# A change to a kernel

A Trainium2 kernel in raw Bass. Each change is traced through the code before it is run; then its result is given, and at the end why.

## The inputs

From the reference program:

~~~python
D_MODEL = 1024
BATCH = 1
SEQ = 256
DEPTH = 2
DN_ALPHA = (2.0 * DEPTH) ** 0.25
DN_BETA = (8.0 * DEPTH) ** -0.25
LN_EPS = 1e-5
NEG_INF = -1e30
D_FF = 256 * ((8 * D_MODEL // 3 + 255) // 256)
MACARON_WEIGHT = 0.5
CONV_CH = D_MODEL
CONV_WIDTH = 31
SSM_D_INNER = D_MODEL
SSM_HEAD_DIM = 64
SSM_HEADS = SSM_D_INNER // SSM_HEAD_DIM
SSM_GROUPS = 4
SSM_HEADS_PER_GROUP = SSM_HEADS // SSM_GROUPS
SSM_STATE = 128
SSM_CONV_WIDTH = 4
SSM_CHUNK = 256
SSM_CONV_DIM = SSM_D_INNER + 2 * SSM_GROUPS * SSM_STATE
NSA_HEAD_DIM = 64
NSA_HEADS = D_MODEL // NSA_HEAD_DIM
NSA_KV_HEADS = 4
NSA_GQA = NSA_HEADS // NSA_KV_HEADS
CMP_LEN = 32
CMP_STRIDE = 16
CMP_HIDDEN = 2 * NSA_HEAD_DIM
SEL_BLOCK = 64
N_SELECT = 16
WINDOW = 512
Q_BLOCK = 64
FORCED_SCORE = 1e4
ROPE_THETA = 10000.0
N_BRANCH = 3
A_IN = 2 * CONV_CH
B_IN = 2 * SSM_D_INNER + 2 * SSM_GROUPS * SSM_STATE + SSM_HEADS
C_IN = NSA_HEADS * NSA_HEAD_DIM + 6 * NSA_KV_HEADS * NSA_HEAD_DIM + 3 * NSA_HEADS
def setup_inputs(seed=0):
    out = dict(first_inputs(seed))
    for name, value in second_inputs(seed + 1).items():
        if name != "x":
            out[name + "_2"] = value
    return out
def setup_inputs(seed=0):
    import zlib
    import numpy as np
    out = dict(_drawn_inputs(seed))
    spreads = {}
    factors = {'ada_b': 8.0,
     'conv_a_b': 8.0,
     'norm_a_g': 8.0,
     'norm_a_b': 8.0,
     'ssm_conv_b': 8.0,
     'ssm_a_log': 2.668,
     'ssm_d': 6.433,
     'ssm_norm_w': 8.0,
     'cmp_pe_k': 8.0,
     'cmp_pe_v': 8.0,
     'cmp_k_w1': 8.0,
     'cmp_k_w2': 8.0,
     'cmp_v_w1': 4.925,
     'cmp_v_w2': 4.173,
     'norm_mix_2': 3.054,
     'att_q_norm_2': 8.0,
     'att_k_norm_2': 8.0,
     'att_sinks_2': 61.792,
     'm_head_norm_2': 7.019}
    for name, (base, spread) in spreads.items():
        noise = np.random.default_rng([zlib.crc32(name.encode()), seed]).standard_normal(out[name].shape)
        drawn = base * np.exp(spread * noise) if base else spread * noise
        out[name] = __import__('jax').numpy.asarray(drawn.astype(out[name].dtype))
    for name, factor in factors.items():
        out[name] = (out[name] * factor).astype(out[name].dtype)
    return out
~~~

## The kernel

This version passes the check below. Parts that the changes do not touch are left out, as marked.

~~~python
from contextlib import ExitStack
import numpy as np
import concourse.bass as bass
from concourse import mybir
F32 = mybir.dt.float32
F32R = mybir.dt.float32r
BF16 = mybir.dt.bfloat16
ALU = mybir.AluOpType
ACT = mybir.ActivationFunctionType
AX = mybir.AxisListType.X
P = 128
S = 256
D = 1024
ND = D // P
DEPTH = 2
RING = 9
# ... lines 17 to 21 left out
TAPS_A, TAPS_B = 31, 4
# ... lines 23 to 78 left out
    at, out = 0, {}
# ... lines 80 to 96 left out
    con = np.zeros((P, CON["all"]), f)
# ... lines 98 to 115 left out
    for par in range(2):
# ... lines 117 to 150 left out
class Modulation:
    def __init__(self, sem):
        self.landed = [sem(f"ada_landed{k}") for k in range(ND)]
        self.used, self.summed, self.columns = sem("ada_used"), sem("ada_summed"), sem("ada_columns")
        self.rows, self.mixed = sem("ada_rows"), sem("ada_mixed")
    def group(self, l, stage, it=0):
        return l * 9 + 2 + 3 * stage + it
# ... lines 158 to 160 left out
    def __init__(self, per_layer, landed, done, base=0):
        self.n, self.landed, self.done, self.base = per_layer, landed, done, base
# ... lines 163 to 187 left out
def memory(nc, ctx):
# ... lines 189 to 203 left out
    eb = sb("eb", 2048)
    cmp_, cmp_parts = typed_twice("cmp", 2048)
# ... lines 206 to 211 left out
    ac, acr = typed_twice("ac", ND * S)
# ... lines 213 to 225 left out
    m.con = sb("con", CON["all"])
    m.con_of = lambda name, n=P, at=0: m.con[:, CON[name] + at:CON[name] + at + n]
    m.conb = sb("conb", max(CON1["all"], CON2["all"]))
    m.par = sb("par", PAR1["all"])
    m.cvec = sb("cvec", 16)
    m.mod = sb("mod", 72)
    m.sc1 = sb("sc1", 24)
    m.raw = sb("raw", 24)
    m.raw_moved = sb("raw_moved", 16)
    m.zero = sb("zero", 512, BF16)
# ... lines 236 to 242 stand in the diff
    m.hid, m.hidlo = tiles(pt[:, 768:1536], 3), tiles(ptr[:, 768:1536], 3)
    m.hidhi = tiles(ptr[:, 1536:2304], 3)
    m.apad = tiles(ap_[:], ND)
    m.merged = tiles(ap_[:, 0:ND * S], ND)
    m.ac = tiles(ac[:], ND)
    m.oT = m.ac
# ... lines 249 to 252 left out
    m.pcmp = cmp_[:, 0:1024].rearrange("p (a h n) -> p a h n", a=2, h=16)
    m.ptc = cmp_[:, 1024:2048].rearrange("p (g t) -> p g t", g=4)
# ... lines 255 to 272 left out
    m.sums = small[:, 444:452].rearrange("p (b r) -> p b r", b=2)
    m.fac = small[:, 452:460].rearrange("p (b r) -> p b r", b=2)
    m.esink = small[:, 460:468].rearrange("p (b r) -> p b r", b=2)
    m.aexp = small[:, 468:469]
    m.dtw = kv[0:16, 0:1280].rearrange("p (k t) -> p k t", k=5)
# ... lines 278 to 285 left out
    m.dtraw = pt[0:16, 1536:1792]
# ... lines 287 to 289 left out
    m.mm = pt[:, 768:1536].rearrange("p (b t) -> p b t", b=2)
# ... lines 291 to 312 left out
    m.ps = ctx.enter_context(nc.psum_tensor("ps", [P, 8, 512], F32))
    return m
def chunk_of(m, i):
    at = ((m.first + i) % RING) * 1024
# ... lines 317 to 320 left out
    at = ((m.first + i) % HIGH) * 1024
    return m.high[:, at:at + 1024]
def low_of(m, i):
    at = ((m.first + i) % RING) * 1024
    return m.low[:, at:at + 1024]
def product3(mm, out, m, i, k, xh, xl, start, stop, cols=(0, P), **kw):
    a, b = k * P + cols[0], k * P + cols[1]
    hi, lo = high_of(m, i)[:, a:b], low_of(m, i)[:, a:b]
    mm(out, hi, xh, start=start, stop=False, **kw)
    mm(out, hi, xl, start=False, stop=False, **kw)
    return mm(out, lo, xh, start=False, stop=stop, **kw)
def product3_tokens(mm, out, m, i, k, xh, xl, start, stop, cols=(0, P)):
    a, b = k * P + cols[0], k * P + cols[1]
    hi, lo = high_of(m, i)[:, a:b], low_of(m, i)[:, a:b]
    mm(out, xh, hi, start=start, stop=False)
    mm(out, xl, hi, start=False, stop=False)
    return mm(out, xh, lo, start=False, stop=stop)
def two(ps, bank, a=0, n=256):
    return ps[:, bank, a:a + 2 * n].rearrange("p (n t) -> p n t", n=2)
def stream_weights(sp, m, source, stream):
    def load(c, it=0):
        src = source[bass.ds(c + it * RING, 1)].rearrange("a p n -> (a p) n")
        slot = stream.slot(0, c)
        sp.wait_ge(stream.done, stream.done_value(0, c - RING, it))
        sp.dma_start(m.ring[:, slot * 1024:(slot + 1) * 1024], src).then_inc(stream.landed[slot], 16)
    whole = DEPTH * stream.n // RING
    with sp.Fori(0, whole) as it:
        for c in range(RING):
            load(c, it)
    for c in range(whole * RING, DEPTH * stream.n):
        load(c)
def column_sums(t, mm, m, ada, s):
    t.wait_ge(ada.summed, s + 1)
    for j in range(8):
        last = mm(m.ps[:, 7, j:j + 1], m.ada_acc[:, j * P:(j + 1) * P], m.con_of("ones", 1), start=True, stop=True)
    last.then_inc(ada.columns, 1)
def modulation_rows(t, mm, m, ada, g):
    for k in range(ND):
        t.wait_ge(ada.landed[k], 16 * (g + 1))
        c = m.cvec[:, k:k + 1].to_broadcast([P, 32])
# ... lines 361 to 372 stand in the diff
    landed, done = stream.landed, stream.done
    mm = nc.tensor.matmul
    def layer(l):
        m.first = stream.first(l)
        at = lambda name, k: l * SIGNALS1[name] + k
# ... lines 378 to 390 left out
        def accumulate_ones(bank, src, signal, k0, ones):
            for n in range(ND):
                t.wait_ge(sem[signal], at(signal, k0 + n + 1))
                last = mm(ps[:, bank, 0:S], ones, src[:, n], start=n == 0, stop=n == ND - 1)
            return last
        def layer_norm(at, src, sq, mu_bank, var_bank, resid_k):
            accumulate_ones(mu_bank, src, resid_k[0], resid_k[1], con("mean")).then_inc(sem["mu"], 1)
# ... lines 398 to 400 left out
        def ffn(q, cb):
# ... lines 402 to 405 left out
            def up(i, f, fk):
                for c in range(2):
                    t.wait_ge(sem["lo"], at("lo", 2 * NF * q + 2 * fk + c + 1))
# ... lines 409 to 412 left out
            def up_first(i):
                t.wait_ge(sem["lo"], at("lo", 2 * NF * q + 2))
# ... lines 415 to 431 left out
            with t.Fori(0, 3) as it:
                for j in range(6):
                    up(cb + 2 + 3 * j, 1 + j, 6 * it + 1 + j)
                    if j == 5:
                        column_sums(t, mm, m, ada, ada.summed_group(l, q, it))
                    down(cb + 4 + 3 * j, j, 6 * it + j)
            for f in range(19, NF):
                up(cb + 3 * f - 1, f, f)
                down(cb + 3 * f + 1, f - 1, f - 1)
# ... lines 441 to 446 stand in the diff
            if n >= 4:
                t.wait_ge(sem["glu"], at("glu", n - 3))
            elif n == 3:
# ... lines 450 to 457 left out
                        if k == ND - 1:
                            last.then_inc(done, 1)
# ... lines 460 to 470 stand in the diff
                t.wait_ge(sem["glu"], at("glu", n + 5))
            else:
# ... lines 473 to 483 stand in the diff
        for a in range(2):
            for k in range(ND):
# ... lines 486 to 492 left out
        for n in range(8):
            t.wait_ge(sem["copied"], at("copied", 10 + n))
            project(C_Q + 2 * n, ps[:, unit(j), 0:S]).then_inc(done, 1)
            project(C_Q + 2 * n + 1, ps[:, unit(j), S:2 * S]).then_inc(done, 1)
            j += 1
            if n == 3:
                t.wait_ge(sem["aconv"], at("aconv", 4))
                accumulate_ones(0, m.ac, "aconv", 0, con("mean")).then_inc(sem["mu"], 1)
        rms(1, m.sq_a, 1)
        for b in range(2):
            t.wait_ge(sem["copied"], at("copied", 18 + b))
            for c in range(2):
# ... lines 505 to 525 left out
        def out_product(i, out, src):
            t.wait_ge(landed[stream.slot(l, i)], landed_at(i))
# ... lines 528 to 535 left out
        for b in range(2):
            for g in range(4):
                t.wait_ge(sem["rope"], at("rope", 4 * b + g + 1))
                src = m.kraw[:, b, g // 2]
# ... lines 540 to 544 left out
        for b in range(2):
            t.wait_ge(sem["kpe"], at("kpe", b + 1))
            for c in range(2):
                i = C_CK + 2 * b + c
                t.wait_ge(landed[stream.slot(l, i)], landed_at(i))
# ... lines 550 to 573 left out
        ident16 = m.con[0:16, CON["ident"]:CON["ident"] + 16]
        t.wait_ge(sem["gelu"], at("gelu", 1))
        t.wait_ge(sem["dtv"], at("dtv", 1))
# ... lines 577 to 582 stand in the diff
        t.wait_ge(sem["dttc"], at("dttc", 1))
        tri, ones = con("tri"), con("ones")
        adt = [m.dtt[:, 32:48], m.dtt[:, 48:64]]
        b = unit(j)
        mm(ps[:, b, 0:16], tri, adt[0], start=True, stop=True)
        mm(ps[:, b, 16:32], ones, adt[0], start=True, stop=False)
# ... lines 589 to 592 left out
        for h in range(4):
            if h == 0:
                t.wait_ge(sem["kcmp"], at("kcmp", 1))
            elif h == 1:
# ... lines 597 to 609 left out
            t.wait_ge(sem["mm"], at("mm", h + 1))
# ... lines 611 to 615 left out
        for a in range(2):
            t.wait_ge(sem["xdt"], at("xdt", 2 * a + 2))
            for h in range(16):
                lo = 64 * (h % 2)
# ... lines 620 to 631 left out
        def decay(h):
            mm(ps[:, unit(j), 0:S], m.con[0:16, CON["ident"] + h:CON["ident"] + h + 1].to_broadcast([16, P]),
               m.dtw[:, 2], start=True, stop=True).then_inc(sem["bc"], 1)
# ... lines 635 to 692 left out
        def scores(i):
# ... lines 694 to 697 left out
            for r in range(4):
                h = 4 * g + r
                lo = 64 * (h % 2)
# ... lines 701 to 730 left out
        def three_groups(n):
            i = C_PC + n
            t.wait_ge(landed[stream.slot(l, i)], landed_at(i))
# ... lines 734 to 793 left out
        for n in range(8):
            if n >= 4:
                t.wait_ge(sem["resid"], at("resid", 5 + n))
            t.wait_ge(landed[stream.slot(l, C_WO + n)], landed_at(C_WO + n))
# ... lines 798 to 813 left out
def scalar1(nc, a, m, sem, stream, ada, par_source, aside, con_source, con_b, next_hi):
    ps, con = m.ps, m.con_of
    landed, done = stream.landed, stream.done
    act = nc.scalar.activation
    def layer(l):
        m.first = stream.first(l)
        at = lambda name, k: l * SIGNALS1[name] + k
        landed_at = lambda i, rounds=0: stream.landed_value(l, i, rounds)
        done_at = lambda i, rounds=0: stream.done_value(l, i, rounds)
        par = lambda name, at=0, n=1: m.par[:, PAR1[name] + at:PAR1[name] + at + n]
        bank = lambda j: 4 + j % 4
        def high(i, rounds=0):
            made = next_hi if i >= N1 and l == DEPTH - 1 else sem["hi"]
            act(high_of(m, i), chunk_of(m, i), ACT.Copy).then_inc(made, 1)
        def first_highs(cb):
            for i in range(cb, cb + HIGH):
                a.wait_ge(landed[stream.slot(l, i)], landed_at(i))
# ... lines 831 to 841 left out
        def later_high(i, rounds=0):
            a.wait_ge(landed[stream.slot(l, i)], landed_at(i, rounds))
            a.wait_ge(done, done_at(i - HIGH, rounds))
            high(i)
        def ffn(q, cb):
# ... lines 847 to 850 left out
            def hidden_high(f, fk):
                a.wait_ge(sem["hid"], at("hid", q * NF + fk + 1))
                act(m.hidhi[:, f % 3], m.hid[:, f % 3], ACT.Copy).then_inc(sem["hidhi"], 1)
# ... lines 854 to 874 left out
        def squares(k, src, dst, signal, k0, var_bank, park=False):
            for n in range(ND):
                a.wait_ge(sem[signal], at(signal, k0 + n + 1))
                act(dst[:, n], src[:, n], ACT.Square).then_inc(sem["sq"], 1)
            if park:
                a.dma_start(aside, src).then_inc(sem["aside"], 16)
            a.wait_ge(sem["var"], at("var", k + 1))
            act(m.sd, ps[:, var_bank, 0:S], ACT.Sqrt, bias=con("eps", 1)).then_inc(sem["sd"], 1)
        if l == 0:
            first_highs(C_FFN0)
# ... lines 885 to 893 stand in the diff
            a.wait_ge(done, done_at(C_GLU + 2 * n + 1))
# ... lines 895 to 902 stand in the diff
        for n in range(8):
# ... lines 904 to 911 stand in the diff
            later_high(C_Z + 2 * n + 3)
            a.wait_ge(done, done_at(C_Z + 2 * n + 1))
# ... lines 914 to 918 left out
        act(m.dtraw, ps[0:16, bank(j), S:2 * S], ACT.Identity, bias=par("dtb")[0:16]).then_inc(copied, 1)
        later_high(C_SMALL + 3)
        j += 1
        for n in range(4):
            later_high(C_Q + 2 * n + 3)
            a.wait_ge(done, done_at(C_Q + 2 * n + 1))
            act(m.qr[:, 2 * n:2 * n + 2], two(ps, bank(j)), ACT.Copy, scale=0.125).then_inc(copied, 1)
            later_high(C_Q + 2 * n + 4)
            j += 1
        for b, dst in enumerate((m.kc, m.vc)):
# ... lines 929 to 937 left out
        for n in range(ND):
            a.wait_ge(sem["cent"], at("cent", 8 + n + 1))
            act(m.sq_a[:, n], m.ac[:, n], ACT.Square).then_inc(sem["sq"], 1)
        for b in range(2):
            later_high(C_KS + 2 * b + 3)
            a.wait_ge(done, done_at(C_KS + 2 * b + 1))
            act(m.kraw[:, b], two(ps, bank(j)), ACT.Copy).then_inc(copied, 1)
# ... lines 945 to 948 left out
        for b in range(2):
            later_high(C_VS + 2 * b + 3)
            a.wait_ge(done, done_at(C_VS + 2 * b + 1))
            act(m.vt[:, b], two(ps, bank(j)), ACT.Copy).then_inc(copied, 1)
            later_high(C_VS + 2 * b + 4)
            j += 1
# ... lines 955 to 960 stand in the diff
                act(m.gate_a[:, n // 2], ps[:, 2 + n // 2 % 2, 0:S], ACT.Copy).then_inc(sem["gcopy"], 1)
                if n // 2 + 3 < 8:
# ... lines 963 to 971 left out
        last.then_inc(sem["gelu"], 1)
        j += 1
# ... lines 974 to 983 stand in the diff
            later_high(gate_b(n))
        j += 1
        a.wait_ge(sem["acs"], at("acs", 1))
        act(m.nacs, ps[:, bank(j), 0:32], ACT.Copy, scale=-1.0)
        act(m.dtw[:, 2], ps[0:16, bank(j), S:2 * S], ACT.Copy).then_inc(sem["acsc"], 1)
        j += 5
        s_unit = j + 4
        def decayed(h):
            a.wait_ge(sem["arg"], at("arg", h + 1))
            act(m.ee[:, h % 2], m.ee[:, h % 2], ACT.Exp).then_inc(sem["ee"], 1)
# ... lines 994 to 997 left out
        def high_after(i, before):
            a.wait_ge(landed[stream.slot(l, i)], landed_at(i))
# ... lines 1000 to 1002 left out
        for h in range(16):
            if h < 15:
                decayed(h + 1)
            if h in (2, 3):
                k = h - 2
                a.wait_ge(sem["cmx"], at("cmx", k + 1))
                act(m.pcmp[:, k, :, 0:CMP], m.pcmp[:, k, :, 0:CMP], ACT.Exp).then_inc(sem["cex"], 1)
            if h in (6, 10, 14):
                square_y(h // 2 - 3, h // 2 - 1)
            if h % 2 == 1:
                n = h // 2
                a.wait_ge(done, done_at(gate_b(n)))
                act(m.gate_b_raw[n], ps[:, bank(s_unit + 2 + 8 * (h // 4) + (2 if n % 2 == 0 else 7 if h < 15 else 5)), 0:S],
                    ACT.Copy).then_inc(sem["gcopy"], 1)
# ... lines 1017 to 1023 left out
        for k in range(2):
            a.wait_ge(sem["ct"], at("ct", k + 1))
            act(m.ptc[:, 2 * k:2 * k + 2], two(ps, bank(s_unit + 32 + k)), ACT.Copy).then_inc(sem["ptc"], 1)
# ... lines 1027 to 1049 left out
        def heads_out(g):
            a.wait_ge(sem["pv"], at("pv", 2 * g + 2))
            act(m.oT[:, 2 * g:2 * g + 2], two(ps, 0), ACT.Copy).then_inc(sem["oc"], 1)
        def keep_gate(n, bank_):
            a.wait_ge(done, done_at(gate_c(n)))
            act(m.gate_c[:, n], ps[:, bank_, 0:S], ACT.Copy).then_inc(sem["gcopy"], 1)
# ... lines 1056 to 1083 left out
            a.dma_start(m.par[:], par_source[l + 1]).then_inc(sem["par"], 16)
        squares(4, m.h, m.u, "cent", 24, 5)
    a.dma_start(m.par[:], par_source[0]).then_inc(sem["par"], 16)
    for l in range(DEPTH):
        layer(l)
def add_modulation(nc, v, m, ada, g, s, k):
    v.wait_ge(ada.landed[k], 16 * (g + 1))
# ... lines 1091 to 1094 left out
        last = nc.vector.tensor_scalar(m.ada_acc, m.ada[k], c, None, ALU.mult)
    else:
        last = nc.vector.scalar_tensor_tensor(m.ada_acc, m.ada[k], c, m.ada_acc, ALU.mult, ALU.add)
    last.then_inc(ada.used, 1)
# ... lines 1099 to 1108 left out
def affine(nc, v, m, i, g, b):
    tt, ts = nc.vector.tensor_tensor, nc.vector.tensor_scalar
    e = lambda k: m.entry[:, 32 * i + 8 * k:32 * i + 8 * k + 8]
    sc1 = m.sc1[:, 8 * i:8 * i + 8]
    ts(sc1, m.mod[:, 24 * i + 8:24 * i + 16], 1.0, None, ALU.add)
    ts(e(2), g, ALPHA, None, ALU.mult)
    ts(e(3), b, ALPHA, None, ALU.mult)
    v.drain()
    tt(e(0), g, sc1, ALU.mult)
    tt(e(1), b, sc1, ALU.mult)
    v.drain()
    tt(e(1), e(1), m.mod[:, 24 * i:24 * i + 8], ALU.add)
    v.drain()
def vector1(nc, v, m, sem, stream, ada, squared):
    ps, con = m.ps, m.con_of
    landed, done = stream.landed, stream.done
    tt, ts, stt = nc.vector.tensor_tensor, nc.vector.tensor_scalar, nc.vector.scalar_tensor_tensor
    def layer(l):
        m.first = stream.first(l)
        at = lambda name, k: l * SIGNALS1[name] + k
        landed_at = lambda i, rounds=0: stream.landed_value(l, i, rounds)
        done_at = lambda i, rounds=0: stream.done_value(l, i, rounds)
        par = lambda name, at=0, n=1: m.par[:, PAR1[name] + at:PAR1[name] + at + n]
        c1 = lambda name, n=P, at=0: m.conb[:, CON1[name] + at:CON1[name] + at + n]
        bank = lambda j: 4 + j % 4
        HIGHS = 3 * NF + MIX1
        def low(i, count):
            v.wait_ge(sem["hi"], at("hi", count))
            tt(low_of(m, i), chunk_of(m, i), high_of(m, i), ALU.subtract).then_inc(sem["lo"], 1)
# ... lines 1138 to 1159 left out
        def residual(k0, i, place, ready, lows):
            v.wait_ge(sem["based"], at("based", i + 1))
            for n in range(ND):
                ready(n)
                lows(n)
                stt(m.h[:, n], place(n), gate(i, n), m.h[:, n], ALU.mult, ALU.add).then_inc(sem["resid"], 1)
        def centre(k, src, bank_, k0, dst=None):
            v.wait_ge(sem["mu"], at("mu", k + 1))
            for n in range(ND):
                tt((src if dst is None else dst)[:, n], src[:, n], ps[:, bank_, 0:S], ALU.subtract).then_inc(sem["cent"], 1)
# ... lines 1170 to 1173 left out
        def norm(at, bank_, dst=None):
# ... lines 1175 to 1181 left out
        def ffn(q, cb, keep, next_low):
# ... lines 1183 to 1217 left out
            def ready(n):
                if n in (0, 2, 4):
                    v.wait_ge(sem["pairs"], at("pairs", 3 * q + n // 2 + 1))
                elif n == 6:
# ... lines 1222 to 1228 left out
        def keep_first():
            v.wait_ge(sem["par"], at("par", 16))
            tt(m.mod[:, 16:40], m.raw[:], par("ada_b", 16, 24), ALU.add)
            v.drain()
            half_gate(0)
# ... lines 1234 to 1245 stand in the diff
            nc.vector.tensor_copy(m.ln_last[:, 0:8], par("ln_g", 16, 8))
            nc.vector.tensor_copy(m.ln_last[:, 8:16], par("ln_b", 16, 8))
            v.drain()
            v.nop().then_inc(sem["layer_done"], 1)
            half_gate(2)
            affine(nc, v, m, 0, m.ln_last[:, 0:8], m.ln_last[:, 8:16])
# ... lines 1252 to 1255 left out
        norm((0, 0), 4, m.ac)
        enter(1, m.ac)
        nc.vector.memset(m.apad[:, :, 0:TAPS_A - 1], 0.0)
        nc.vector.memset(m.xpad[:, :, 0:TAPS_B - 1], 0.0)
        def glu(n):
            v.wait_ge(sem["sg"], at("sg", n + 1))
# ... lines 1262 to 1269 stand in the diff
                    if k == 0:
                        ts(sums(n), src[:, n, 0:S], par(w, n * taps), par(b, n), ALU.mult, ALU.add)
                    elif k < taps - 1:
                        stt(sums(n), src[:, n, k:k + S], par(w, n * taps + k), sums(n), ALU.mult, ALU.add)
# ... lines 1274 to 1286 stand in the diff
        centre(1, m.ac, 0, 8)
        for n in (8, 12):
            v.wait_ge(sem["copied"], at("copied", n // 2 + 2))
            conv(m.xc, m.xpad, "xw", "xb", TAPS_B, n, 2, "xconv")
        for b, (src, pe) in enumerate(((m.kc, "pek"), (m.vc, "pev"))):
            v.wait_ge(sem["copied"], at("copied", 18 + b))
            for q in range(16):
                last = ts(m.kp[b][:, q].rearrange("p (g n) -> p g n", g=4), src[:, :, 2 * q:2 * q + 225:16],
                          par(pe, q), None, ALU.add)
            last.then_inc(sem["kpe"], 1)
# ... lines 1297 to 1302 stand in the diff
        cos, sin = c1("cos", S), c1("sin", S)
        for n in range(4):
# ... lines 1305 to 1309 left out
            tt(q, q, tmp, ALU.add).then_inc(sem["rope"], 1)
            j += 1
        for n in range(8):
# ... lines 1313 to 1317 left out
            tt(k, k, tmp, ALU.add).then_inc(sem["rope"], 1)
# ... lines 1319 to 1328 left out
        tt(m.kcmp, m.kcmp, tmp, ALU.add).then_inc(sem["kcmp"], 1)
        j += 1
        v.wait_ge(sem["vb"], at("vb", 1))
        for r in range(4):
            last = nc.vector.tensor_copy(m.vb[32 * r:32 * r + 32, :, r // 2, (r % 2) * 64:(r % 2) * 64 + 64],
# ... lines 1334 to 1346 stand in the diff
                v.wait_ge(sem["outsg"], at("outsg", 1 + branch))
            v.wait_ge(done, done_at(chunk))
            tt(g, y, g, ALU.mult)
            v.drain()
            tt(m.merged[:, n], m.merged[:, n], g, ALU.add).then_inc(sem["outm"], 1)
        def first_branch(n, chunk, b):
            v.wait_ge(done, done_at(chunk))
            tt(m.merged[:, n], ps[:, b, 0:S], m.gate_a[:, n], ALU.mult).then_inc(sem["outm"], 1)
        v.wait_ge(sem["outsg"], at("outsg", 1))
# ... lines 1356 to 1361 stand in the diff
        for h in range(4):
            v.wait_ge(sem["xt"], at("xt", h + 1))
# ... lines 1364 to 1368 left out
        wide = lambda t, n, k: t.rearrange("p (h d) -> p h d", d=1).to_broadcast([P, n, k])
        for a in range(2):
            v.wait_ge(sem["cs"], at("cs", a + 1))
            p = m.pcmp[:, a, :, 0:CMP]
            for odd in range(2):
                s = ps[:, bank(j + odd), 0:128].rearrange("p (h n) -> p h n", h=8)[:, :, 0:CMP]
                last = tt(p[:, odd::2], s, both(c1("cmask", CMP, 16 * a), 8, CMP), ALU.add)
# ... lines 1376 to 1397 left out
        def compressed_maxima():
# ... lines 1399 to 1402 left out
            for a in range(2):
                p = m.pcmp[:, a, :, 0:CMP]
                tt(p, p, wide(m.cst[:, 0, a], 16, CMP), ALU.subtract).then_inc(sem["cmx"], 1)
# ... lines 1406 to 1418 left out
        def compressed_weights():
            for a in range(2):
                p = m.pcmp[:, a, :, 0:CMP]
                tt(p, p, wide(m.cst[:, 1, a], 16, CMP), ALU.mult).then_inc(sem["cp"], 1)
# ... lines 1423 to 1426 left out
        for h in range(16):
# ... lines 1428 to 1431 left out
            tt(m.mm[:, h % 2], m.ee[:, h % 2], m.cbm[:, g % 2], ALU.mult).then_inc(sem["mm"], 1)
# ... lines 1433 to 1435 left out
                exponent(h + 1)
            if r == 3:
# ... lines 1438 to 1443 stand in the diff
                compressed_weights()
            if h in (5, 9, 13):
# ... lines 1446 to 1448 left out
            elif h == 14:
# ... lines 1450 to 1478 left out
        for n in range(ND):
            stt(m.yb[:, n], m.yb[:, n], par("nw", n), m.rs, ALU.mult, ALU.mult).then_inc(sem["bnorm"], 1)
# ... lines 1481 to 1507 left out
    v.wait_ge(sem["par"], 16)
# ... lines 1509 to 1513 left out
    for n in range(ND):
        stt(m.h[:, n], m.h[:, n], m.ln_last[:, n:n + 1], m.rs_h[:], ALU.mult, ALU.mult).then_inc(sem["whole"], 1)
# ... lines 1516 to 1518 left out
def gpsimd1(nc, g, m, sem, stream, ada, ada_source):
    def load(group, k):
        g.dma_start(m.ada[k], ada_source[bass.ds(group * ND + k, 1)].rearrange("a p n -> (a p) n"))\
            .then_inc(ada.landed[k], 16)
    def load_later(group, k):
        g.wait_ge(ada.used, (group - 1) * ND + k + 1)
        load(group, k)
    for k in range(ND):
        g.dma_start(m.ada[k], ada_source[k]).then_inc(ada.landed[k], 16)
    for k in range(ND):
        g.wait_ge(ada.used, k + 1)
        g.dma_start(m.ada[k], ada_source[ND + k]).then_inc(ada.landed[k], 16)
    def layer(l):
        m.first = stream.first(l)
        at = lambda name, k: l * SIGNALS1[name] + k
# ... lines 1534 to 1541 left out
        def ffn(q, cb):
            for k in range(ND):
                load_later(ada.group(l, 2 * q), k)
            low_down(cb + 4, q, 0)
            def steps(it, more):
                for j in range(6):
                    low_down(cb + 7 + 3 * j, q, 6 * it + 1 + j)
# ... lines 1549 to 1569 stand in the diff
        layer(l)
def log1p(nc, v, y, z, z2, out, p):
    tt, ts, stt = nc.vector.tensor_tensor, nc.vector.tensor_scalar, nc.vector.scalar_tensor_tensor
    ts(z, y, 2.0, None, ALU.add)
    v.drain()
    nc.vector.reciprocal(z, z)
    v.drain()
    tt(z, z, y, ALU.mult)
    v.drain()
    tt(z2, z, z, ALU.mult)
    v.drain()
    ts(p, z2, 1.0 / 15, None, ALU.mult)
    v.drain()
    for c in (13, 11, 9, 7, 5, 3):
        stt(p, p, 1.0 / c, z2, ALU.add, ALU.mult)
        v.drain()
    stt(out, p, 1.0, z, ALU.add, ALU.mult)
    v.drain()
    ts(out, out, 2.0, None, ALU.mult)
    v.drain()
def tensor2(nc, t, m, sem, stream, pairs, con_b):
    ps, con = m.ps, m.con_of
    landed, done = stream.landed, stream.done
    mm = nc.tensor.matmul
    def layer(l):
        m.first = stream.first(l)
        at = lambda name, k: at2(l, name, k)
# ... lines 1597 to 1599 left out
        unit = lambda j: 4 + j % 4
# ... lines 1601 to 1691 left out
        def scores(i):
# ... lines 1693 to 1695 left out
            for r in range(4):
                lo = 64 * (r % 2)
# ... lines 1698 to 1734 left out
            t.wait_ge(sem["mm"], at("mm", h + 1))
# ... lines 1736 to 1741 left out
        for h in range(4):
            lo = 64 * (h % 2)
# ... lines 1744 to 1765 left out
        for b, src in enumerate((m.att, m.hm)):
            for q in range(4):
# ... lines 1768 to 1775 left out
                t.wait_ge(landed[stream.slot(l, i)], landed_at(i))
# ... lines 1777 to 1783 left out
        for q in range(4):
            for c in range(2):
                i = E_OUT + 2 * q + c
                t.wait_ge(landed[stream.slot(l, i)], landed_at(i))
# ... lines 1788 to 1796 left out
        def up(i, f, fk):
            t.wait_ge(sem["lo"], at("lo", fk + 1))
# ... lines 1799 to 1802 left out
        def down(i, f, fk, last=False):
# ... lines 1804 to 1811 left out
        t.wait_ge(sem["lo"], at("lo", 1))
# ... lines 1813 to 1827 left out
def scalar2(nc, a, m, sem, stream, whole):
    ps, con = m.ps, m.con_of
    landed, done = stream.landed, stream.done
    act = nc.scalar.activation
    def layer(l):
        m.first = stream.first(l)
        at = lambda name, k: at2(l, name, k)
        landed_at = lambda i, rounds=0: stream.landed_value(l, i, rounds)
        done_at = lambda i, rounds=0: stream.done_value(l, i, rounds)
        par = lambda name, at=0, n=1: m.par2[:, l * PAR2["all"] + PAR2[name] + at:l * PAR2["all"] + PAR2[name] + at + n]
        bank = lambda j: 4 + j % 4
        def high(i):
            act(high_of(m, i), chunk_of(m, i), ACT.Copy).then_inc(sem["hi"], 1)
        def later_high(i, rounds=0):
            a.wait_ge(landed[stream.slot(l, i)], landed_at(i, rounds))
# ... lines 1843 to 1855 left out
        def high_u(i, dst):
            for n in range(ND):
                a.wait_ge(sem["umod"], at("umod", 8 * i + n + 1))
                act(dst[:, n], m.u[:, n], ACT.Copy).then_inc(sem["uhi"], 1)
# ... lines 1860 to 1863 left out
        for n in range(3):
# ... lines 1865 to 1867 left out
            for c in range(2 if n < 2 else 1):
                src = ps[:, bank(3 * c if n == 0 else j), c * S:(c + 1) * S]
# ... lines 1870 to 1883 left out
        for i, dst in ((E_QM, m.qm), (E_KM, m.km)):
# ... lines 1885 to 2000 left out
def vector2(nc, v, m, sem, stream, pairs, con_b):
    ps, con = m.ps, m.con_of
    landed, done = stream.landed, stream.done
    tt, ts, stt = nc.vector.tensor_tensor, nc.vector.tensor_scalar, nc.vector.scalar_tensor_tensor
    def layer(l):
        m.first = stream.first(l)
        at = lambda name, k: at2(l, name, k)
        landed_at = lambda i, rounds=0: stream.landed_value(l, i, rounds)
        done_at = lambda i, rounds=0: stream.done_value(l, i, rounds)
        par = lambda name, at=0, n=1: m.par2[:, l * PAR2["all"] + PAR2[name] + at:l * PAR2["all"] + PAR2[name] + at + n]
        c2 = lambda name, n=P, at=0: m.conb[:, CON2[name] + at:CON2[name] + at + n]
        bank = lambda j: 4 + j % 4
# ... lines 2013 to 2034 left out
        for n in range(5):
            b = bank(16 + n)
            dst = m.qa[:, n] if n < 4 else m.kda
# ... lines 2038 to 2116 left out
            tt(m.mm[:, h % 2], m.ee[:, h % 2], m.qkm[:, h % 2], ALU.mult).then_inc(sem["mm"], 1)
# ... lines 2118 to 2145 left out
            tt(low_of(m, i), chunk_of(m, i), high_of(m, i), ALU.subtract).then_inc(sem["lo"], 1)
# ... lines 2147 to 2183 left out
        at = lambda name, k: at2(l, name, k)
# ... lines 2185 to 2201 left out
def build(nc, x, c, con, con1, con2, stream1, ada_w, stream2, par1, par2, aside, out):
    with ExitStack() as ctx:
        m = memory(nc, ctx)
        sem = lambda name: ctx.enter_context(nc.semaphore(name))
# ... lines 2206 to 2208 left out
        second = Stream(N2, first.landed, first.done, DEPTH * N1)
        ada = Modulation(sem)
# ... lines 2211 to 2274 left out
def pack1(i):
    streams, pars = [], []
    for l in range(DEPTH):
# ... lines 2278 to 2294 left out
        mixed = {gate_c(n): gate[2][n:n + 1] for n in range(8)}
# ... lines 2296 to 2318 left out
        for name, src in (("pek", "cmp_pe_k"), ("pev", "cmp_pe_v")):
# ... lines 2320 to 2366 left out
    con, con1, con2 = constants()
# ... lines 2368 to 2382 left out
~~~

## The check

Each version is built for the chip and then run in the instruction-level simulator with its race detector on. The run must end, and the outputs must be finite and agree with the reference within bounds. A version can fail by a data race, a semaphore race, a deadlock, NaN or inf, wrong values, a read of memory that it has not written, or a refusal by the build. The simulator fills memory that was never written with NaN and refuses most reads of bytes that still belong to an earlier tile.

## Change 1, to the kernel above

~~~diff
--- before.py
+++ after.py
@@ -236,7 +236,9 @@
     m.eb, m.pt = eb, pt
     m.ada = [buf[:, k * 1024:(k + 1) * 1024] for buf, n in ((xc, 4), (z, 2), (qr, 2)) for k in range(n)]
     m.ada_acc = eb[:, 0:1024]
-    m.ada_rows = [eb[:, n * S:(n + 1) * S] for n in range(3)]
+    m.ada_rows = eb[:, 0:S]
+    m.ada_late = m.ada[0:4] + [eb[:, 0:1024], eb[:, 1024:2048]] + m.ada[0:2]
+    m.ada_mixed = [cmp_[:, 0:1024], cmp_[:, 1024:2048]]
     m.uhi_ffn = tiles(acr[:], ND)
     m.sq = tiles(eb[:], ND)
     m.silu = tiles(pt[:, 0:768], 3)
@@ -361,12 +363,9 @@
         for j in range(4):
             last = mm(m.ps[32 * j:32 * j + 32, 2, 0:S], c, m.ada[k][:, j * S:(j + 1) * S], start=k == 0, stop=k == ND - 1)
         last.then_inc(ada.used, 1)
-def turned_place(m, n):
-    return m.ps[:, 3, n * S:(n + 1) * S] if n < 2 else m.ps[:, 2, S:2 * S]
-def modulation_columns(nc, m, n):
+def modulation_columns(nc, m):
     for a in range(2):
-        last = nc.tensor.transpose(turned_place(m, n)[:, a * P:(a + 1) * P], m.ada_rows[n][:, a * P:(a + 1) * P],
-                                   m.con_of("ident"))
+        last = nc.tensor.transpose(m.ps[:, 3, a * P:(a + 1) * P], m.ada_rows[:, a * P:(a + 1) * P], m.con_of("ident"))
     return last
 def tensor1(nc, t, m, sem, stream, ada):
     ps, con = m.ps, m.con_of
@@ -441,6 +440,7 @@
             down(cb + 65, 21, 21, last=True)
         ffn(0, C_FFN0)
         layer_norm((0,), m.h, m.u, 4, 5, ("resid", 0))
+        modulation_rows(t, mm, m, ada, ada.group(l, 1))
         unit = lambda j: 4 + j % 4
         j = 0
         for n in range(8):
@@ -460,11 +460,9 @@
             else:
                 project(C_GLU + 2 * n, ps[:, unit(j), 0:S]).then_inc(done, 1)
                 project(C_GLU + 2 * n + 1, ps[:, unit(j), S:2 * S]).then_inc(done, 1)
-            if n in (1, 4):
-                modulation_rows(t, mm, m, ada, ada.group(l, 1, n // 3))
-            elif n in (2, 5):
-                t.wait_ge(ada.rows, l * 3 + n // 3 + 1)
-                modulation_columns(nc, m, n // 3)
+            if n == 2:
+                t.wait_ge(ada.rows, l + 1)
+                modulation_columns(nc, m).then_inc(ada.mixed, 1)
             j += 1
         for n in range(12):
             if n < 4:
@@ -473,11 +471,6 @@
                 t.wait_ge(sem["copied"], at("copied", n - 3))
             project(C_XBC + 2 * n, ps[:, unit(j), 0:S]).then_inc(done, 1)
             project(C_XBC + 2 * n + 1, ps[:, unit(j), S:2 * S]).then_inc(done, 1)
-            if n == 0:
-                modulation_rows(t, mm, m, ada, ada.group(l, 1, 2))
-            elif n == 1:
-                t.wait_ge(ada.rows, l * 3 + 3)
-                modulation_columns(nc, m, 2).then_inc(ada.mixed, 1)
             j += 1
         t.wait_ge(sem["copied"], at("copied", 9))
         low_made(C_SMALL)
@@ -577,6 +570,10 @@
         for k in range(4):
             last = mm(ps[:, unit(j), 16 * k:16 * k + 16], m.dtw[:, 3 + k // 2, (k % 2) * P:(k % 2 + 1) * P],
                       ident16, start=True, stop=True)
+        for n in range(2):
+            for k in range(8):
+                last = mm(ps[:, unit(j), P + 8 * n + k:P + 8 * n + k + 1], m.ada_mixed[n][:, k * P:(k + 1) * P],
+                          con("ones", 1), start=True, stop=True)
         last.then_inc(sem["dtt"], 1)
         j += 1
         t.wait_ge(sem["kcr"], at("kcr", 1))
@@ -885,9 +882,6 @@
         ffn(0, C_FFN0)
         squares(0, m.ac, m.u, "cent", 0, 5, park=True)
         high_u(1, m.uhi)
-        def modulation_kept(n):
-            a.wait_ge(ada.used, ND * (ada.group(l, 1, n) + 1))
-            act(m.ada_rows[n], ps[:, 2, 0:S], ACT.Copy).then_inc(ada.rows, 1)
         j = 0
         for n in range(8):
             later_high(C_GLU + 2 * n + 3)
@@ -895,8 +889,9 @@
             if n >= 4:
                 a.wait_ge(sem["glu"], at("glu", n - 3))
             act(m.sg[:, n % 4], ps[:, bank(j if n > 0 else 3), S:2 * S], ACT.Sigmoid).then_inc(sem["sg"], 1)
-            if n in (1, 4):
-                modulation_kept(n // 3)
+            if n == 0:
+                a.wait_ge(ada.used, ND * (ada.group(l, 1) + 1))
+                act(m.ada_rows, ps[:, 2, 0:S], ACT.Copy).then_inc(ada.rows, 1)
             later_high(C_GLU + 2 * n + 4)
             j += 1
         copied = sem["copied"]
@@ -904,8 +899,6 @@
             later_high(C_XBC + 2 * n + 3)
             a.wait_ge(done, done_at(C_XBC + 2 * n + 1))
             act(m.xpad[:, 2 * n:2 * n + 2, TAPS_B - 1:], two(ps, bank(j)), ACT.Copy).then_inc(copied, 1)
-            if n == 0:
-                modulation_kept(2)
             later_high(C_XBC + 2 * n + 4)
             j += 1
         for n in range(4):
@@ -955,6 +948,11 @@
         for n in range(ND):
             a.wait_ge(sem["anrs"], at("anrs", n + 1))
             act(m.ac[:, n], m.ac[:, n], ACT.Silu, scale=par("ag", n), bias=par("abb", n)).then_inc(sem["anorm"], 1)
+        a.wait_ge(sem["kpe"], at("kpe", 2))
+        act(m.dtw[:, 0], m.dtraw, ACT.Abs)
+        act(m.aexp[0:16], par("alog")[0:16], ACT.Exp)
+        a.drain()
+        act(m.dtw[:, 1], m.dtw[:, 0], ACT.Exp, scale=-1.0).then_inc(sem["dtexp"], 1)
         for n in range(NXB):
             if n % 2 == 0:
                 a.wait_ge(done, done_at(C_GA + n // 2))
@@ -974,10 +972,6 @@
         a.wait_ge(sem["kc1"], at("kc1", 1))
         act(m.kcr, ps[:, bank(j), 0:60], ACT.Copy).then_inc(sem["kcr"], 1)
         j += 3
-        act(m.dtw[:, 0], m.dtraw, ACT.Abs)
-        act(m.aexp[0:16], par("alog")[0:16], ACT.Exp)
-        a.drain()
-        act(m.dtw[:, 1], m.dtw[:, 0], ACT.Exp, scale=-1.0).then_inc(sem["dtexp"], 1)
         act(m.gate_a[:], m.gate_a[:], ACT.Sigmoid).then_inc(sem["outsg"], 1)
         j += 4
         for n in range(2):
@@ -1234,12 +1228,22 @@
             affine(nc, v, m, 1, par("ln_g", 0, 8), par("ln_b", 0, 8))
         def keep_mixed():
             v.wait_ge(ada.mixed, l + 1)
-            for n in range(3):
-                tt(m.mod[:, 40 + 8 * n:48 + 8 * n].rearrange("p (j a) -> p j a", a=2),
-                   turned_place(m, n).rearrange("p (a j r) -> p j a r", a=2, j=4)[:, :, :, 0],
-                   par("ada_b", 40 + 8 * n, 8).rearrange("p (j a) -> p j a", a=2), ALU.add)
-            v.drain()
-            affine(nc, v, m, 2, par("ln_g", 8, 8), par("ln_b", 8, 8))
+            tt(m.mod[:, 40:48].rearrange("p (j a) -> p j a", a=2),
+               ps[:, 3, 0:S].rearrange("p (a j r) -> p j a r", a=2, j=4)[:, :, :, 0],
+               par("ada_b", 40, 8).rearrange("p (j a) -> p j a", a=2), ALU.add)
+            v.drain()
+        def mix_group(it, k, bank_):
+            g = ada.group(l, 1, it)
+            tile = (m.ada, m.ada_late)[it - 1][k]
+            sums = ps[:, bank_:bank_ + 2, :]
+            wide = lambda t: t.rearrange("p (b n) -> p b n", b=2)
+            c = m.cvec[:, k:k + 1]
+            v.wait_ge(ada.landed[k], 16 * (g + 1))
+            if k == 0:
+                last = ts(sums, wide(tile), c, None, ALU.mult)
+            else:
+                last = stt(sums if k < ND - 1 else wide(m.ada_mixed[it - 1]), wide(tile), c, sums, ALU.mult, ALU.add)
+            last.then_inc(ada.used, 1)
         def keep_last():
             tt(m.mod[:, 64:72], m.raw[:, 0:8], par("ada_b", 64, 8), ALU.add)
             tt(m.mod[:, 0:16], m.raw[:, 8:24], par("ada_next", 0, 16), ALU.add)
@@ -1262,8 +1266,8 @@
             tt(m.apad[:, n, TAPS_A - 1:], ps[:, bank(n), 0:S], m.sg[:, n % 4], ALU.mult).then_inc(sem["glu"], 1)
         for n in range(4):
             glu(n)
-        v.drain()
-        def conv(dst, src, w, b, taps, lo, bank_, signal, between=()):
+        keep_mixed()
+        def conv(dst, src, w, b, taps, lo, bank_, signal, beside=lambda k: None):
             sums = lambda n: ps[:, bank_ + (n - lo) // 2, (n - lo) % 2 * S:(n - lo) % 2 * S + S]
             for k in range(taps):
                 for n in range(lo, lo + 4):
@@ -1274,13 +1278,20 @@
                     else:
                         stt(dst[:, n], src[:, n, k:k + S], par(w, n * taps + k), sums(n), ALU.mult, ALU.add)\
                             .then_inc(sem[signal], 1)
-                if k in between:
-                    glu(lo + 4 + between.index(k))
+                beside(k)
                 v.drain()
         v.wait_ge(sem["aside"], at("aside", 16))
-        conv(m.ac, m.apad, "aw", "ab", TAPS_A, 0, 0, "aconv", between=(3, 5, 7, 9))
-        keep_mixed()
-        conv(m.ac, m.apad, "aw", "ab", TAPS_A, 4, 2, "aconv")
+        def beside_first(k):
+            if k in (3, 5, 7, 9):
+                glu(4 + (k - 3) // 2)
+            elif k >= 12 and k % 2 == 0 and k < 28:
+                mix_group(1, (k - 12) // 2, 2)
+        late = (2, 4, 6, 8, 10, 12, 16, 20)
+        def beside_second(k):
+            if k in late:
+                mix_group(2, late.index(k), 0)
+        conv(m.ac, m.apad, "aw", "ab", TAPS_A, 0, 0, "aconv", beside_first)
+        conv(m.ac, m.apad, "aw", "ab", TAPS_A, 4, 2, "aconv", beside_second)
         for n in (0, 4):
             v.wait_ge(sem["copied"], at("copied", n // 2 + 2))
             conv(m.xc, m.xpad, "xw", "xb", TAPS_B, n, 2, "xconv")
@@ -1297,6 +1308,13 @@
         inverse_root(1)
         for n in range(ND):
             tt(m.ac[:, n], m.ac[:, n], m.rs, ALU.mult).then_inc(sem["anrs"], 1)
+        v.wait_ge(sem["dtexp"], at("dtexp", 1))
+        log1p(nc, v, m.dtw[:, 1], m.dtw[:, 0], m.dtw[:, 2], m.dtw[:, 3], m.dtw[:, 4])
+        ts(m.dtw[:, 0], m.dtraw, 0.0, None, ALU.max)
+        v.drain()
+        tt(m.dtw[:, 3], m.dtw[:, 3], m.dtw[:, 0], ALU.add)
+        v.drain()
+        ts(m.dtw[:, 4], m.dtw[:, 3], m.aexp[0:16], -1.0, ALU.mult, ALU.mult).then_inc(sem["dtv"], 1)
         j = 31
         def both(t, n=2, k=S):
             return t.rearrange("p (a t) -> p a t", a=1).to_broadcast([P, n, k])
@@ -1334,13 +1352,6 @@
                                          ps[32 * r:32 * r + 32, bank(j), 0:256].rearrange("p (g d) -> p g d", g=4))
         last.then_inc(sem["vbc"], 1)
         j += 1
-        v.wait_ge(sem["dtexp"], at("dtexp", 1))
-        log1p(nc, v, m.dtw[:, 1], m.dtw[:, 0], m.dtw[:, 2], m.dtw[:, 3], m.dtw[:, 4])
-        ts(m.dtw[:, 0], m.dtraw, 0.0, None, ALU.max)
-        v.drain()
-        tt(m.dtw[:, 3], m.dtw[:, 3], m.dtw[:, 0], ALU.add)
-        v.drain()
-        ts(m.dtw[:, 4], m.dtw[:, 3], m.aexp[0:16], -1.0, ALU.mult, ALU.mult).then_inc(sem["dtv"], 1)
         def add_branch(branch, n, y, chunk):
             g = (m.gate_b, m.gate_c)[branch - 1][:, n]
             if n == 0:
@@ -1356,6 +1367,7 @@
         for n in range(4):
             first_branch(n, C_PA + n, n)
         v.wait_ge(sem["dtt"], at("dtt", 1))
+        tt(m.mod[:, 48:64], ps[:, bank(j), P:P + 16], par("ada_b", 48, 16), ALU.add)
         nc.vector.tensor_copy(m.dtt, ps[:, bank(j), 0:64]).then_inc(sem["dttc"], 1)
         v.drain()
         j += 2
@@ -1438,6 +1450,8 @@
                 first_branch(4 + g, C_SSM + 3 * g + 1, bank(s_unit + 2 + 8 * g + 4))
             if h == 0:
                 compressed_maxima()
+            elif h == 3:
+                affine(nc, v, m, 2, par("ln_g", 8, 8), par("ln_b", 8, 8))
             elif h == 4:
                 compressed_factors()
             elif h == 6:
@@ -1549,21 +1563,29 @@
                     if j < 4 and more:
                         for k in range(2 * j, 2 * j + 2):
                             load_later(ada.group(l, 2 * q, it + 1), k)
-            with g.Fori(0, 2) as it:
+            with g.Fori(0, 3 if q == 0 else 2) as it:
                 steps(it, True)
-            steps(2, False)
+            if q == 1:
+                steps(2, False)
             for f in range(19, 21):
                 low_down(cb + 3 * f + 4, q, f)
             low_down(cb + 65, q, 21)
         ffn(0, C_FFN0)
-        for k in range(ND):
-            load_later(ada.group(l, 1), k)
+        second, third = ada.group(l, 1, 1), ada.group(l, 1, 2)
+        def load_late(k):
+            if k < 6:
+                g.wait_ge(ada.used, second * ND + k + 1)
+            else:
+                g.wait_ge(ada.used, third * ND + k - 5)
+            g.dma_start(m.ada_late[k], ada_source[third * ND + k]).then_inc(ada.landed[k], 16)
+        late = {20: 0, 22: 1, 24: 2, 26: 3, 27: 4, 29: 5, 35: 6, 37: 7}
         for n, i in enumerate(range(C_MIX, C_CK)):
             low(i)
-            for it, after in ((1, 6), (2, 13)):
-                if after <= n < after + 4:
-                    for k in range(2 * (n - after), 2 * (n - after) + 2):
-                        load_later(ada.group(l, 1, it), k)
+            if 3 <= n < 7:
+                load_later(second, 2 * (n - 3))
+                load_later(second, 2 * (n - 3) + 1)
+            elif n in late:
+                load_late(late[n])
         g.wait_ge(sem["umod"], at("umod", 17))
         ffn(1, C_FFN1)
     for l in range(DEPTH):
~~~

### Trace

1. The hunks in order.
 - memory: `ada_rows` becomes one [P,256] view of eb; `ada_late` is xc's four tiles, eb's two halves, then xc tiles 0 and 1 again; `ada_mixed` is the two halves of cmp.
 - modulation_columns: bank 3 columns 0:256 only.
 - tensor1: group(l,1) rows move ahead of the GLU loop; columns at n==2; the later row groups go; 16 one-column matmuls join the dtt unit at columns 128:144.
 - scalar1: rows copy at n==0; the dt block moves ahead of the gate_a loop, behind kpe>=2.
 - vector1: `keep_mixed` after glu(3); `mix_group` with running sums in banks 2:4, then 0:2; `log1p` moved up; `mod[:,48:64]` read from the dtt unit; `affine` at h==3.
 - gpsimd1: Fori of 3 for q==0; loads of the second and third groups moved.

2. Group numbering. `group(l,1,it)` = 9l+5+it, so for l=0 the groups are 5, 6, 7; FFN0 is 2, 3, 4 and FFN1 is 8, 9, 10. `ada.used` counts 8 per group. With q=0, `Fori(0,3)` with more=True loads group(l,0,it+1) for it=0,1,2, that is 3, 4, 5. So group 5 is loaded inside FFN0, after used >= 4*8+k+1, meaning group 4 tile k was consumed. For q==1 the trips remain 2 and a plain `steps(2, False)`. The counts agree.

3. Is tile k of group 5 written into xc, z or qr while they hold live values? Inside FFN0 those buffers already carry groups 2 to 4, so one more group in the same phase adds no new tenant. In the second layer those buffers were released earlier on the same terms.

4. Second-group loads: `load_later(second,k)` for k=0..7 at n=3..6 waits used >= 5*8+k+1 = 41+k, which tensor's group 5 rows supply before the GLU loop. Tiles 6 and 7 live in qr, 4 and 5 in z. Scalar writes `m.qr[:, 2*n:2*n+2]` in the C_Q loop, after the XBC loop and the small part. Group 6 tiles 6 and 7 are consumed at k=24 and 26 of the first convolution. What holds scalar's qr write until then? The C_Q writes follow done for C_Q chunks, and tensor's chunks follow `low` from gpsimd's lows, in chunk order.

5. Gpsimd's low order supplies part of that ordering. C_MIX chunks are indexed n from 0. GLU takes 16 chunks (n=0..15) and XBC 24 (16..39), then C_SMALL and C_Q. At n=20 `load_late(0)` waits used >= 6*8+1 = 49, at 27 tile 4 waits 53, and at 29 tile 5 waits 54. At n=35 tile 6 waits used >= 7*8+1 = 57 and tile 7 at 37 waits 58. Used=57 is the third group's k=0, and `ada.used` is incremented in order on vector, so all eight of group 6 are done by then. Gpsimd therefore makes C_Q lows (n>=41) only after group 6 is consumed, which protects qr and z.

6. Late tile 6 reuses xc tile 0, after third k=0 has read it; tile 7 reuses tile 1 after k=1. Late tiles 4 and 5 are eb's halves. eb columns 0:256 hold `ada_rows`, read by tensor's transposes at n==2. Tile 4 waits used >= 53, which is group 6 k=4; vector got there through `keep_mixed`, waiting `ada.mixed >= l+1`, incremented by the last transpose. That closes rows. eb also backs `m.sq`, whose use in `squares` here takes dst m.u. The old ada_acc users were vector and tensor before. Nothing reads eb 1024:2048 between FFN0 and n=27.

7. xc late tiles: vector's conv into m.xc for n in (0,4) follows the second convolution. Its beside_second reads third k=7 at tap 20, before. Same engine, in order, with `v.drain()` after each tap, so the reads are finished.

8. Does landed counting match? Each group adds 16 per k, so third at k waits 16*(7+1) = 128, and each k is loaded once per group through `landed[k]`. The two physical placements share the semaphore only sequentially: third k's load waits used for second k, which itself waited on landed. Group 8 loads in FFN1 follow `load_later(8,k)`: used >= 7*8+k+1. Fine.

9. Deadlock question: gpsimd at n=35 blocks until vector reaches third k=0, at tap 2 of the second convolution. Vector needs the first convolution, which needs glu(4..7), so GLU chunks 0..15 low by gpsimd: already made. It also needs `aside`, from scalar's earlier DMA. Conv taps themselves wait only on landed. At n=20, used 49 occurs at tap 12 of the first convolution, after glu(7) at tap 9. glu(7) needs chunks up to 15 and sg(8). Scalar reaches sg for n=7 through `later_high(C_GLU+2n+3)`, chunk 17, and ring slots whose done values precede it. Scalar's `later_high` waits done of i-HIGH, with tensor ahead. Low 17 is made by gpsimd before 20. No cycle.

10. Second group in beside_second: k=0 at tap 2 needs late tile 0, loaded at n=20; tile 6 at tap 16 needs n=35, tile 7 at tap 20 needs n=37. Gpsimd's lows up to 37 need highs from scalar, which need ring loads and done of XBC chunks. Chunk i's high waits done(i-HIGH); tensor's XBC unit n>=4 waits copied n-3 (scalar), with earlier n waiting on glu at n+5, up to 8 at n=3, given in the first convolution. Scalar's copies write xpad and need no vector step past glu. No loop.

11. PSUM. `mix_group(1,k,2)` puts [P,2,512] fp32 in banks 2 and 3 whole. First convolution sums live in banks 0 and 1 (lo=0, bank_=0). Bank 2 previously held modulation rows, copied by scalar before `ada.rows`; bank 3 columns 0:256 held the transpose, read by vector in keep_mixed. glu reads bank(n) for n = 4..7 in 4..7, though for n=0 the sigmoid uses bank(3)=7, and GLU unit for n==0 is on bank 4/7. So no clash. `mix_group(2,k,0)` uses banks 0 and 1 while the second convolution's sums are in 2 and 3. Group 6's final stt at tap 26 reads banks 2:4 and writes cmp, ahead of tap 0 of the second convolution by several drains. The next user of bank 0 is tensor's `accumulate_ones(0, m.ac, "aconv", 0, ...)`: issued at Q n==3 after aconv >= 4.

12. That wait is the suspicion: accumulate_ones waits aconv 1..8 for n=0..7, but its first matmul is issued at aconv >= 4, after only the first convolution. It writes bank 0 columns 0:256 with n=0 while third-group sums may be in banks 0:2. Does anything hold it? Tensor must have done Q chunks up to n==3, index C_Q+7, n about 51. Gpsimd lows above 37 come after `load_late(7)`, which needs only used >= 58, third k=1 at tap 4. From there until tap 20, vector is updating `sums` in bank 0 through k=6, and k=7 reads them.

13. Does the rest delay tensor? Q units wait `copied` 10+n from scalar, whose later waits are done and landed, and qr tiles are protected. `low_made`, lines left out in project, wait on `lo_g` or `lo_m`, which gpsimd or vector makes. Gpsimd's range is C_MIX to C_CK with no further wait on used after n=37. Low waits sem hi and, unseen, little else. Thus tensor can reach Q n==3 with the second convolution between taps 4 and 20, if 14 or more chunk steps fit; the convolution's remaining 16 taps contain 64 stt of 256 columns plus mixes of 1024, roughly 16*4*0.4 = 26 µs plus. Tensor chunks need a product of 8 k with three matmuls, about 24*0.11 = 3 µs each, so 14 chunks take about 40 µs or more. Timing likely favours vector, yet the order needs a semaphore.

14. A wait before it: `t.wait_ge(sem["aconv"], at("aconv", 4))` remains as before the change, where conv sums of the first half used banks 0 and 1. Nothing printed raises the bound to the third group. In accumulate_ones, n=0's matmul needs only aconv >= 1. The race detector judges ordering, not times. One indirect order could exist: the weight ring is loaded by SP on done only; scalar's C_Q steps wait done; tensor's `copied` 10..13 come from scalar. None carries vector's tap 20. Gpsimd's `late` 37 carries third k=1 only.

15. Remaining checks. The dt move: dtw is kv columns 0:1280, and `kpe >= 2` shows vector has read kc and vc; log1p still waits dtexp, and `dtv` precedes tensor's use. `ada_mixed` in cmp is read by tensor before `dtt`; vector writes pcmp after waiting dtt and scalar's ptc later. Columns 128:144 lie outside the 64 transposed columns, and each has start=True with nothing accumulating afterwards. `affine` at h==3 follows `mod[:,48:64]` with drains between.

16. Weighing: counts, loads, tiles and the moved dt block close. The exposed place is bank 0: vector's third-group sums through tap 20 against tensor's mean matmul, gated only at aconv 4 on the printed lines. The forecast is an unordered access in PSUM, with the reservation that waits inside `project` and `low` are left out.

Verdict before the run: it fails with a data race (chance of passing: 35 in 100).

### Result

The version failed with a data race.

~~~text
PsumBankConflict: PSUM bank conflict (core 0): PE WRITE(ps) and the earlier DVE READ(ps) both use PSUM bank 0, partitions 0-31, and nothing orders them: the earlier instruction is DVE instruction #458 and engine PE is only synchronized with DVE instructions through #388.
Prior Instruction I-18953 : DVE TensorScalarPtr wait:S[ada_landed7]>=128 out=[dt.float32@cmp_set+1024:[[2048, 128], [1, 1024]]] in=[dt.float32@xc_set+1024:[[4096, 128], [1, 1024]], dt.float32@cvec_set+7:[[16, 128], [1, 1]], dt.float32@ps_set:[[4096, 128], [1, 1024]]] op0=AluOpType.mult reverse0=False op1=AluOpType.add reverse1=False apply_transpose=False is_tensor_scalar_addr=False is_scalar_tensor_tensor=True is_tensor_tensor_scan=False negate_second_output=False  update:S[ada_used]++1
Current Instruction I-2500 :  PE Matmult wait:S[a_aconv]>=1 out=[dt.float32@ps_set:[[4096, 128], [1, 256]]] in=[dt.float32@ac_set:[[2048, 128], [1, 256]], dt.float32@con_set+128:[[899, 128], [1, 128]]] start_tensor_calc=True stop_tensor_calc=False tile_size=(128, 128) tile_position=(0, 0) 
~~~

## Trying a fix

Steps 12 to 14 found it. The DVE read #458, waiting `ada_landed7` >= 128, is `mix_group(2, 7, 0)` at tap 20; PE, synchronized only through #388, writes bank 0 at `aconv` >= 1. The repair must place that matmul behind tap 20: `aconv` 5 comes from tap 30.

~~~diff
--- before.py
+++ after.py
@@ -490,5 +490,5 @@
             j += 1
             if n == 3:
-                t.wait_ge(sem["aconv"], at("aconv", 4))
+                t.wait_ge(sem["aconv"], at("aconv", 5))
                 accumulate_ones(0, m.ac, "aconv", 0, con("mean")).then_inc(sem["mu"], 1)
         rms(1, m.sq_a, 1)
~~~

The fifth `aconv` increment follows every third-group access to banks 0 and 1 on vector, with drains between. No cycle is added, because `accumulate_ones` already waits for counts 5 to 8 before its own end, and the second convolution needs nothing that tensor issues later. The risk is a fault hidden behind this one: an unseen tenant of `cmp_` or `eb`, or the moved dt block. The printed buffer orders look closed, so passing is likelier than not. Chance of passing: 77 in 100.

The patched version passed the check.

The run confirms that the `aconv` 5 bound orders the pair, and no hidden fault appeared; the patched version was not run on a chip. It cures the fault. It gives up overlap of the mean's first four matmuls with the second convolution; the fifth already waited for count 5. A wait there for `ada.used` >= `ND * (ada.group(l, 1, 2) + 1)` would hold only to tap 20, but no run tested it.

## Why change 1 failed

The deciding rule is in the message: two engines use one PSUM bank and partitions, and nothing orders them. Before the change bank 0 held only first-convolution sums there, so `aconv` 4 sufficed. The Trainium skill's PSUM page says such an overlap raises an error on a chip and can return wrong data, so a run on a chip could end with that error or wrong numbers (not run).

The trace in hindsight. The forecast was right, by the true cause. Step 12 decided it, with step 14 noting that "`late` 37 carries third k=1 only".

One number is off. Step 12 says "index C_Q+7, n about 51", but by step 5's own count Q begins at 41 (16 GLU + 24 + 1), so C_Q+7 is 48. Step 13's "14 or more chunk steps" is then 11, and its timing estimate is a guess; the finding does not need it.

Step 5 also gives XBC all 24 chunks. By scalar's loops XBC has 16 and C_Z the last eight, 32 to 39, so lows from 41 on protect qr but not z, if the left-out copy in the C_Z loop writes z. Tiles 4 and 5 in z are covered by gpsimd's waits at n=27 and n=29 (used >= 53 and 54), which come before chunk 32.

Step 8 passes the group 8 loads on `used >= 7*8+k+1`, but that count does not cover xc tiles 0 and 1, which hold the third group's tiles 6 and 7 until counts 63 and 64. The loads at k=0 and k=1 ask only for 57 and 58. What keeps them back is the wait for `umod` 17 ahead of `ffn(1, C_FFN1)`, if, as it seems, vector gives that count in left-out lines after the second convolution. Step 10 calls the group in `beside_second` the second; it is the third.

Steps 3 and 13 leaned partly on left-out lines. The result settles the doubt in step 16 about waits inside `project` and `low`: they do not order this pair. The patched version's pass bears out step 16's judgement that the other places close, as far as the check reaches.

To carry over. When a change lends a PSUM bank to a new running sum, find the accesses to the bank by other engines, reads and writes alike, on either side of the new use. Check that the next one is ordered, directly or through other waits, after the new sum's last access, not just after the old tenant's, and that the one before is ordered ahead of the new sum's first access.
